# A change to a kernel

A Trainium2 kernel in Tile. Each change is traced through the code before it is run; then its result is given, and at the end why.

## The inputs

From the reference program:

~~~python
D_MODEL = 1024
BATCH = 1
SEQ = 1024
DEPTH = 2
DEC_BATCH = 8
DEC_SEQ = 4
PAST_LEN = 8192
PAGE_SIZE = 128
N_META = 16
N_EVEN = (DEPTH + 1) // 2
N_ODD = DEPTH // 2
H_A = 4
DK_A = 128
DV_A = 128
H_B = 4
DK_B = 64
DV_B = 128
GLA_RANK = 16
GLA_TAU = 16.0
LA_CHUNK = 32
D_INNER = 2 * D_MODEL
HEAD_P = 64
H_C = D_INNER // HEAD_P
D_STATE = 128
N_GROUPS = 4
D_CONV = 4
CONV_DIM = D_INNER + 2 * N_GROUPS * D_STATE
SSD_CHUNK = 64
D_FF = -(-8 * D_MODEL // (3 * 256)) * 256
EPS = 1e-6
IN_EVEN = 2 * H_A * DK_A + 2 * H_A * DV_A + 2 * H_B * DK_B + 2 * H_B * DV_B + GLA_RANK
OUT_EVEN = H_A * DV_A + H_B * DV_B
IN_ODD = D_INNER + CONV_DIM + H_C
kernel_name = 'hybrid_hgrn2_gla_mamba2_step'
~~~

The reference program's inputs, by name, type and shape:

~~~text
x_prompt: float32 [1, 1024, 1024]
x_sample: float32 [8, 4, 1024]
state_hgrn: float32 [1, 8, 4, 128, 128]
state_gla: float32 [1, 8, 4, 64, 128]
state_ssm: float32 [1, 8, 32, 64, 128]
state_conv: float32 [1, 8, 3, 3072]
meta_tokens: float32 [16, 1024]
hgrn_gamma: float32 [3, 512]
norm_mix_pre: float32 [2, 1024]
norm_mix_post: float32 [2, 1024]
norm_ffn_pre: float32 [2, 1024]
norm_ffn_post: float32 [2, 1024]
ev_w_in: float32 [1, 1024, 3600]
ev_w_alpha_up: float32 [1, 16, 256]
ev_b_alpha: float32 [1, 256]
ev_norm_a: float32 [1, 128]
ev_norm_b: float32 [1, 128]
ev_w_out: float32 [1, 1024, 1024]
od_w_in: float32 [1, 1024, 5152]
od_conv_w: float32 [1, 4, 3072]
od_conv_b: float32 [1, 3072]
od_dt_bias: float32 [1, 32]
od_a_log: float32 [1, 32]
od_d_skip: float32 [1, 32]
od_norm: float32 [1, 2048]
od_w_out: float32 [1, 2048, 1024]
ffn_w_gate: float32 [2, 1024, 2816]
ffn_w_up: float32 [2, 1024, 2816]
ffn_w_down: float32 [2, 2816, 1024]
~~~

## The kernel

This version passes the check below. Parts that the changes do not touch are left out, as marked.

~~~python
from contextlib import ExitStack
import numpy as np
import concourse.bass as bass
import concourse.bacc as bacc
import concourse.tile as tile
from concourse import mybir
from concourse.bass_utils import run_bass_kernel_spmd
F32 = mybir.dt.float32
F32R = mybir.dt.float32r
AF = mybir.ActivationFunctionType
ALU = mybir.AluOpType
PSUM = bass.MemoryType.PSUM
DRAM = bass.MemoryType.DRAM
P = 128
T = 1072
KD = 8
BLKS = ((0, 304), (304, 384), (688, 384))
EPS = 1e-6
EXPMAX = 4.0e18
SAMPLES = {t: (t - 1,) for t in range(1, 9)}
STRIPS = 29
STRIP = 1072
class Weights:
    def __init__(self, core, seq):
        self.core, self.seq = core, seq
        self.pos, self.done = 0, 0
        self.ready = {}
        self.reserve = 0
        self.raw = {}
        self.rpos = 0
    def _load(self):
        c = self.core
        r = c.raw_p.tile([P, 1024], F32, tag="raw", name="raw")
        c.nc.sync.dma_start(out=r, in_=self.seq[self.rpos])
        self.raw[self.rpos] = r
        self.rpos += 1
    def pump(self, limit):
        c = self.core
        while self.done < len(self.seq) and self.done - self.pos < limit and len(c.free) >= 2 + self.reserve:
            while self.rpos < len(self.seq) and self.rpos <= self.done:
                self._load()
            r = self.raw.pop(self.done)
            hi, lo = c.strip(F32R, "wh"), c.strip(F32R, "wl")
            c.nc.scalar.activation(out=hi.t[:, :1024], in_=r, func=AF.Copy)
            c.nc.vector.tensor_tensor(out=lo.t[:, :1024], in0=r, in1=hi.t[:, :1024].bitcast(F32), op=ALU.subtract)
            self.ready[self.done] = (hi, lo)
            self.done += 1
            if self.rpos < len(self.seq) and self.rpos <= self.done:
                self._load()
    def take(self, n):
        out = []
        for _ in range(n):
            if self.pos not in self.ready:
                self.pos_need()
            out.append(self.ready.pop(self.pos))
            self.pos += 1
        return out
    def pos_need(self):
        while len(self.core.free) < 2:
            self.core.D.force()
        keep, self.reserve = self.reserve, 0
        self.pump(1)
        self.reserve = keep
class Strip:
    def __init__(self, core, i, dt, name):
        self.i = i
        self.t = core.arena.tile([P, STRIP], dt, tag=f"s{i}", name=name)
class Core:
    def __init__(self, ctx, tc, I, O):
        self.tc, self.nc = tc, tc.nc
        self.I, self.O = I, O
        E = ctx.enter_context
        self.const = E(tc.tile_pool(name="const", bufs=1))
        self.arena = E(tc.tile_pool(name="arena", bufs=1))
        self.raw_p = E(tc.tile_pool(name="rawp", bufs=2))
        self.tmp_p = E(tc.tile_pool(name="tmp", bufs=10))
        self.ev = E(tc.tile_pool(name="ev", bufs=2))
        self.ps_p = E(tc.tile_pool(name="ps", bufs=1, space=PSUM))
        self.dram = E(tc.tile_pool(name="dram", bufs=1, space=DRAM))
        self.free = list(range(STRIPS))
        self.xh = self.const.tile([P, KD, T], F32R, name="xh")
        self.xl = self.const.tile([P, KD, T], F32R, name="xl")
        self.ones = self.const.tile([P, P], F32, name="ones")
        self.nc.gpsimd.memset(self.ones, 1.0 / 1024)
        self.eps = self.const.tile([P, 2], F32, name="eps")
        self.nc.gpsimd.memset(self.eps[:, 0:1], EPS)
        self.nc.gpsimd.memset(self.eps[:, 1:2], 4 * EPS)
        self.oh = self.dram.tile([P, 16, T], F32, name="oh")
        self.ol = self.dram.tile([P, 16, T], F32, name="ol")
        self.psn = self.rsn = 0
    def constants(self):
        self.nw = self.load_const("nw", [P, 8, KD])
        self.ident = self.load_const("ident", [P, P])
        self.mask_c = self.load_const("mask_c", [P, P], mybir.dt.int32)
        self.mask_f = self.load_const("mask_f", [P, P], mybir.dt.int32)
        self.mask_s = self.load_const("mask_s", [48, 48], mybir.dt.int32)
        self.onehot = self.load_const("onehot", [96, 8])
    def load_const(self, name, shape, dt=F32):
        t = self.const.tile(shape, dt, name="c_" + name)
        self.nc.sync.dma_start(out=t, in_=self.I[name])
        return t
    def strip(self, dt, name):
        while not self.free:
            self.D.force()
        i = self.free.pop(0)
        return Strip(self, i, dt, name)
    def drop(self, *ss):
        for s in ss:
            self.free.append(s.i)
    def tmp(self, n=384, dt=F32):
        t = self.tmp_p.tile([P, 384], dt, tag="t", name="t")
        return t[:, :n]
    def ps(self, n=512):
        tags = ["mm0", "mm1", "mm2", "kt", "sc", "a0", "a1", "o"][:self.nps]
        tag = tags[self.psn % len(tags)]
        self.psn += 1
        return self.ps_p.tile([P, 512], F32, tag=tag, name="ps")[:, :n]
    nps = 8
    tables = False
    def mm3(self, out, w, x, first, last):
        nc = self.nc
        (wh, wl), (xh, xl) = w, x
        nc.tensor.matmul(out, lhsT=wh, rhs=xh, start=first, stop=False)
        nc.tensor.matmul(out, lhsT=wl, rhs=xh, start=False, stop=False)
        nc.tensor.matmul(out, lhsT=wh, rhs=xl, start=False, stop=last)
    def proj(self, unit, b):
        c0, n = BLKS[b]
        ps = self.ps(n)
        hi, lo = unit
        for k in range(KD):
            s = slice(k * P, (k + 1) * P)
            self.mm3(ps, (hi.t[:, s], lo.t[:, s]),
                     (self.xh[:, k, c0:c0 + n], self.xl[:, k, c0:c0 + n]), k == 0, k == KD - 1)
        return ps
    def split(self, src, hi, lo):
        self.nc.scalar.activation(out=hi, in_=src, func=AF.Copy)
        self.nc.vector.tensor_tensor(out=lo, in0=src, in1=hi.bitcast(F32), op=ALU.subtract)
# ... lines 138 to 152 left out
    def lnexp(self, after=None):
        p = self.nc.scalar.preload_act_table_set("natural_log_exp_and_others")
        if after is None:
            self.tc.keep_in_program_order(p)
        else:
            self.tc.add_manual_dep(p.ins, after.ins.name, mybir.DependencyInfo(
                mybir.DependencyClass.NoSync, mybir.DependencyReason.DATA), reason="lnexp")
    def sumsq(self, acc, c0, n):
        nc = self.nc
        ss = self.tmp(n)
        nc.scalar.activation(out=ss, in_=acc[0].t[:, c0:c0 + n], func=AF.Square)
        for k in range(1, KD):
            sq = self.tmp(n)
            nc.scalar.activation(out=sq, in_=acc[k].t[:, c0:c0 + n], func=AF.Square)
            nc.vector.tensor_tensor(out=ss, in0=ss, in1=sq, op=ALU.add)
            yield
        self.ss = ss
    def prenorm(self, acc, b, w):
        nc = self.nc
        c0, n = BLKS[b]
        yield from self.sumsq(acc, c0, n)
        r = self.rstd(self.ss, n)
        yield
        for k in range(KD):
            xn = self.tmp(n)
            nc.vector.scalar_tensor_tensor(out=xn, in0=acc[k].t[:, c0:c0 + n], scalar=self.nw[:, w, k:k + 1],
                                           in1=r, op0=ALU.mult, op1=ALU.mult)
            self.split(xn, self.xh[:, k, c0:c0 + n], self.xl[:, k, c0:c0 + n])
            yield
    def postnorm(self, acc, b, w, src, dst):
        nc = self.nc
        c0, n = BLKS[b]
# ... lines 185 to 196 left out
    def ffn_gu(self, units, hid, b):
        nc = self.nc
        self.D.need(("xn", b))
        c0, n = BLKS[b]
        for i in range(len(units) // 2):
# ... lines 202 to 209 left out
            yield
    def kblock(self, units, src, acc, b, first):
        nc = self.nc
        c0, n = BLKS[b]
        for m0 in range(0, KD, KBW):
# ... lines 215 to 222 left out
            for m, ps in zip(ms, pss):
                a = acc[m].t[:, c0:c0 + n]
                if first:
                    nc.scalar.activation(out=a, in_=ps, func=AF.Copy)
                else:
                    nc.vector.tensor_tensor(out=a, in0=a, in1=ps, op=ALU.add)
                yield
    def ffn(self, W, side, order=(0, 1, 2)):
        self.tables = True
        acc = None
        for g, m in enumerate(FFG):
# ... lines 234 to 237 left out
            if g + 1 < len(FFG):
# ... lines 239 to 249 left out
                for b in range(3):
                    for _ in self.kblock(dn, hid, acc, b, g == 0):
                        yield
                    W.pump(2 + 2 * b)
            else:
                dn = W.take(m)
                for b in order:
# ... lines 257 to 264 left out
        W.pump(4)
    def spill(self, kt, b, src):
        c0, n = BLKS[b]
        hi, lo = self.tmp(n, F32R), self.tmp(n, F32R)
        self.split(src, hi, lo)
        self.nc.sync.dma_start(out=self.oh[:, kt, c0:c0 + n], in_=hi.bitcast(F32))
        self.nc.sync.dma_start(out=self.ol[:, kt, c0:c0 + n], in_=lo.bitcast(F32))
    def fetch(self, k0, b):
        c0, n = BLKS[b]
        for h in range(0, KD, 4):
            for dst, src in ((self.xh, self.oh), (self.xl, self.ol)):
                self.nc.sync.dma_start(out=dst[:, h:h + 4, c0:c0 + n].bitcast(F32), in_=src[:, k0 + h:k0 + h + 4, c0:c0 + n])
    def sigmoid(self, ps, n):
        nc = self.nc
        s = self.tmp(n)
        nc.scalar.activation(out=s, in_=ps, func=AF.Exp, scale=-1.0)
        nc.vector.tensor_scalar(out=s, in0=s, scalar1=EXPMAX, scalar2=None, op0=ALU.min)
        nc.scalar.activation(out=s, in_=s, func=AF.Ln, bias=1.0)
        nc.scalar.activation(out=s, in_=s, func=AF.Exp, scale=-1.0)
        return s
    def stack(self, dst, src, lo):
        nc = self.nc
        hi = 96 - 32 * lo
        nc.scalar.activation(out=dst[0:32], in_=src[0:32], func=AF.Copy)
        nc.scalar.activation(out=dst[hi:hi + 32], in_=src[0:32], func=AF.Copy)
        nc.vector.tensor_tensor(out=dst[32 * lo:32 * lo + 32], in0=src[0:32], in1=dst[0:32].bitcast(F32), op=ALU.subtract)
    def even_setup(self):
        nc, I = self.nc, self.I
        self.rm = self.strip(F32, "rm")
        nc.sync.dma_start(out=self.rm.t, in_=I["rm_even"])
        self.small = self.ev.tile
        gam = self.ev.tile([P, 3, 4], F32, name="gam", bufs=1)
        nc.sync.dma_start(out=gam, in_=I["gam"])
        mx = self.ev.tile([P, 4], F32, name="gmx", bufs=1)
        nc.vector.tensor_tensor(out=mx, in0=gam[:, 0, :], in1=gam[:, 1, :], op=ALU.max)
        nc.vector.tensor_tensor(out=mx, in0=mx, in1=gam[:, 2, :], op=ALU.max)
        nc.vector.tensor_tensor(out=gam, in0=gam, in1=mx.unsqueeze(1).to_broadcast([P, 3, 4]), op=ALU.subtract)
        nc.scalar.activation(out=gam, in_=gam, func=AF.Exp)
        sm = self.ev.tile([P, 4], F32, name="gsm", bufs=1)
        nc.vector.tensor_tensor(out=sm, in0=gam[:, 0, :], in1=gam[:, 1, :], op=ALU.add)
        nc.vector.tensor_tensor(out=sm, in0=sm, in1=gam[:, 2, :], op=ALU.add)
        nc.vector.reciprocal(out=sm, in_=sm)
        self.lb = self.ev.tile([P, 4], F32, name="lb", bufs=1)
        self.oml = self.ev.tile([P, 4], F32, name="oml", bufs=1)
        nc.vector.tensor_tensor(out=self.lb, in0=gam[:, 0, :], in1=sm, op=ALU.mult)
        nc.vector.tensor_scalar(out=self.oml, in0=self.lb, scalar1=-1.0, scalar2=1.0, op0=ALU.mult, op1=ALU.add)
        self.balpha = self.ev.tile([P, 2], F32, name="balpha", bufs=1)
        nc.sync.dma_start(out=self.balpha, in_=I["balpha"])
        self.wup = self.ev.tile([16, 256], F32, name="wup", bufs=1)
        nc.sync.dma_start(out=self.wup, in_=I["wup"])
        self.hnorm = self.ev.tile([P, 2], F32, name="hnorm", bufs=1)
        nc.sync.dma_start(out=self.hnorm, in_=I["hnorm"])
        self.inv128 = self.ev.tile([P, P], F32, name="inv128", bufs=1)
        nc.gpsimd.memset(self.inv128, 1.0 / 128)
        self.m0 = self.ev.tile([48, 2, 48], F32, name="m0", bufs=1)
        nc.gpsimd.memset(self.m0, 0.0)
        self.mi = self.ki = self.si = 0
    def scan_setup(self):
        self.mring = self.strip(F32, "mring")
        self.nc.gpsimd.memset(self.mring.t[:, :1024], 0.0)
        self.wa = self.strip(F32, "wa")
        self.wc = self.strip(F32, "wc")
        self.kvs = [self.strip(F32R, "kvs") for _ in range(2)]
    def even_units(self):
        I = self.I
        u = lambda n, a, b: [I[n][j] for j in range(a, b)]
        s = u("ev_f", 0, 2) + u("ev_v", 0, 2) + u("ev_q", 0, 2)
        s += u("ev_f", 2, 4) + u("ev_v", 2, 4) + u("ev_q", 2, 4)
        s += u("ev_g", 0, 2) + u("ev_al", 0, 1) + u("ev_kb", 0, 1) + u("ev_vb", 0, 2) + u("ev_qb", 0, 1)
        s += u("ev_g", 2, 4) + u("ev_kb", 1, 2) + u("ev_vb", 2, 4) + u("ev_qb", 1, 2)
        s += u("ev_gb", 0, 4) + u("ev_out", 0, 8)
        return s
    def new_pair(self, i):
        pr = type("Pair", (), {})()
        pr.i, pr.gla = i, i >= 2
        pr.nk = 1 if pr.gla else 2
        pr.done = 0
        pr.E, pr.K, pr.q, pr.v = [], [], [], []
        pr.d1 = self.ev.tile([P, pr.nk, 17], F32, name="d1")
        pr.d2 = self.ev.tile([P, pr.nk, 17], F32, name="d2")
        pr.es = self.ev.tile([P, pr.nk, 17], F32, name="es")
        pr.ess = self.ev.tile([P, pr.nk, 8], F32, name="ess", bufs=4)
        pr.scale = 1.0 / 16 if pr.gla else 1.0
        self.nc.gpsimd.memset(pr.d1, 0.0)
        return pr
    def decay(self, pr, i, b):
        nc = self.nc
        c0, n = BLKS[b]
        E = pr.E[i].t[:, c0:c0 + n]
        nc.vector.tensor_tensor_scan(out=E, data0=self.rm.t[:, c0:c0 + n], data1=E, initial=0.0,
                                     op0=ALU.mult, op1=ALU.add)
        p0 = 48 if b == 0 else 0
        nch = (n - p0) // 64
        ch = (c0 + p0 - 48) // 64
        view = E[:, p0:].rearrange("p (c j) -> p c j", j=64)
        d1 = pr.d1[:, i, ch:ch + nch]
        nc.vector.tensor_copy(out=d1, in_=view[:, :, 31])
        nc.vector.tensor_tensor(out=view, in0=view, in1=d1.unsqueeze(2).to_broadcast([P, nch, 64]), op=ALU.subtract)
        nc.vector.tensor_copy(out=pr.d2[:, i, 1 + ch:1 + ch + nch], in_=view[:, :, 63])
        if b == 0:
            nc.vector.tensor_copy(out=pr.d2[:, i, 0:1], in_=E[:, 47:48])
            nc.scalar.activation(out=pr.ess[:, i, :], in_=E[:, 3:32:4], func=AF.Exp, scale=pr.scale)
        if b == 2:
            nc.vector.tensor_tensor(out=pr.es[:, i, :], in0=pr.d1[:, i, :], in1=pr.d2[:, i, :], op=ALU.add)
            nc.scalar.activation(out=pr.es[:, i, :], in_=pr.es[:, i, :], func=AF.Exp, scale=pr.scale)
        K = pr.K[i].t[:, c0:c0 + n]
        if pr.gla:
            nc.scalar.activation(out=K, in_=E, func=AF.Exp, scale=-pr.scale)
        else:
            t = self.tmp(n)
            nc.scalar.activation(out=t, in_=E, func=AF.Exp, scale=-1.0)
            nc.vector.tensor_tensor(out=K, in0=K, in1=t, op=ALU.mult)
        nc.scalar.activation(out=E, in_=E, func=AF.Exp, scale=pr.scale)
    def ev_f(self, pr, i, b, ps):
        nc = self.nc
        c0, n = BLKS[b]
        if b == 0:
            pr.E.append(self.strip(F32, "E"))
            pr.K.append(self.strip(F32, "K"))
            pr.q.append(pr.E[i])
        h = 2 * pr.i + i
        E, K = pr.E[i].t[:, c0:c0 + n], pr.K[i].t[:, c0:c0 + n]
        f = self.sigmoid(ps, n)
        nc.vector.tensor_scalar(out=f, in0=f, scalar1=self.oml[:, h:h + 1], scalar2=self.lb[:, h:h + 1],
                                op0=ALU.mult, op1=ALU.add)
        nc.vector.tensor_scalar(out=K, in0=f, scalar1=-1.0, scalar2=1.0, op0=ALU.mult, op1=ALU.add)
        nc.scalar.activation(out=E, in_=f, func=AF.Ln)
        self.decay(pr, i, b)
    def ev_alow(self, b, ps):
        c0, n = BLKS[b]
        if b == 0:
            self.alow = self.strip(F32, "alow")
        self.nc.scalar.activation(out=self.alow.t[:16, c0:c0 + n], in_=ps[:16], func=AF.Copy)
    def ev_alpha(self, pr, b):
        nc = self.nc
        c0, n = BLKS[b]
        if b == 0:
            pr.E.append(self.strip(F32, "E"))
            pr.K.append(self.strip(F32, "K"))
        j = pr.i - 2
        ps = self.ps(n)
        nc.tensor.matmul(ps, lhsT=self.wup[:, j * P:(j + 1) * P], rhs=self.alow.t[:16, c0:c0 + n], start=True, stop=True)
        u, a = self.tmp(n), self.tmp(n)
        nc.vector.tensor_scalar(out=u, in0=ps, scalar1=self.balpha[:, j:j + 1], scalar2=None, op0=ALU.add)
        nc.vector.scalar_tensor_tensor(out=a, in0=u, scalar=-1.0, in1=u, op0=ALU.mult, op1=ALU.min)
        nc.scalar.activation(out=a, in_=a, func=AF.Exp)
        nc.scalar.activation(out=a, in_=a, func=AF.Ln, bias=1.0)
        nc.vector.scalar_tensor_tensor(out=pr.E[0].t[:, c0:c0 + n], in0=u, scalar=0.0, in1=a,
                                       op0=ALU.min, op1=ALU.subtract)
        self.decay(pr, 0, b)
    def ev_k(self, pr, b, ps):
        c0, n = BLKS[b]
        K = pr.K[0].t[:, c0:c0 + n]
        self.nc.vector.tensor_tensor(out=K, in0=ps, in1=K, op=ALU.mult)
    def ev_q(self, pr, i, b, ps):
        nc = self.nc
        c0, n = BLKS[b]
        if not pr.gla:
            E = pr.E[i].t[:, c0:c0 + n]
            nc.vector.tensor_tensor(out=E, in0=ps, in1=E, op=ALU.mult)
            return
        if b == 0:
            pr.q = [self.strip(F32, "q0"), self.strip(F32, "q1")]
            nc.gpsimd.memset(pr.q[0].t[64:], 0.0)
            nc.gpsimd.memset(pr.q[1].t[:64], 0.0)
        for e in range(2):
            r = slice(64 * e, 64 * e + 64)
            nc.vector.scalar_tensor_tensor(out=pr.q[e].t[r, c0:c0 + n], in0=ps[r], scalar=0.125,
                                           in1=pr.E[0].t[r, c0:c0 + n], op0=ALU.mult, op1=ALU.mult)
    def proj_v(self, pr, units, b):
        nc = self.nc
        if b == 0:
            pr.v = [self.strip(F32, "v") for _ in range(3)]
        for t in ((0, 1, 2), (3, 4, 5), (6, 7, 8))[b]:
            c0 = 0 if t == 0 else 48 + P * (t - 1)
            ps = self.ps(256)
            for k in range(KD):
                hi, lo = units[k // 4]
                s = slice((k % 4) * 256, (k % 4) * 256 + 256)
                xh, xl = self.xh[:, k, c0:c0 + P], self.xl[:, k, c0:c0 + P]
                nc.tensor.matmul(ps, lhsT=xh, rhs=hi.t[:, s], start=k == 0, stop=False)
                nc.tensor.matmul(ps, lhsT=xh, rhs=lo.t[:, s], start=False, stop=False)
                nc.tensor.matmul(ps, lhsT=xl, rhs=hi.t[:, s], start=False, stop=k == KD - 1)
            nc.scalar.activation(out=self.vt(pr, t), in_=ps, func=AF.Copy)
            yield
    def vt(self, pr, t):
        return pr.v[t // 4].t[:, (t % 4) * 256:(t % 4) * 256 + 256]
    def bank(self, tag):
        return self.ps_p.tile([P, 512], F32, tag=tag, name="b_" + tag)
    def rstd_small(self, ss, n, inv):
        nc = self.nc
        v = self.ev.tile([P, n], F32, name="rs_v")
        r = self.ev.tile([P, n], F32, name="rs_r")
        u = self.ev.tile([P, n], F32, name="rs_u")
        nc.vector.tensor_scalar(out=v, in0=ss, scalar1=inv, scalar2=EPS, op0=ALU.mult, op1=ALU.add)
        nc.scalar.activation(out=r, in_=v, func=AF.Ln)
        nc.scalar.activation(out=r, in_=r, func=AF.Exp, scale=-0.5)
        nc.vector.tensor_tensor(out=u, in0=r, in1=r, op=ALU.mult)
        nc.vector.tensor_tensor(out=u, in0=u, in1=v, op=ALU.mult)
# ... lines 464 to 466 left out
    def gscan(self, pr):
        nc, I, O = self.nc, self.I, self.O
        nk, q, K = pr.nk, pr.q, pr.K
        kx = lambda e: min(e, nk - 1)
        st_in, st_out, pr_out = (("gl_in", "gl_s", "gl_p") if pr.gla else ("hg_in", "hg_s", "hg_p"))
        f0 = (pr.i - 2) if pr.gla else 2 * pr.i
        v0 = self.vt(pr, 0)
        kTs, Ms, Ss, obs = {}, {}, {}, {}
        def rows(e, kT):
            if pr.gla:
                return slice(64 * e, 64 * e + 64), kT[:, 64 * e:64 * e + 64]
            return slice(0, P), kT[:, e * P:(e + 1) * P]
        def keys(t):
            c0, w = self.tile_cols(t)
            kT = self.kslot()
            b = self.bank("kt")
            for i in range(nk):
                nc.tensor.transpose(b[:w, i * P:(i + 1) * P], K[i].t[:, c0:c0 + w], self.ident)
            nc.scalar.activation(out=kT[:w, :nk * P], in_=b[:w, :nk * P], func=AF.Copy)
            return kT
        def meta():
# ... lines 488 to 490 left out
            self.stack(vs, v0, 2)
            bm = self.bank("a0")
            S = self.sslot(nk)
            for e in range(2):
                r0, kk = rows(e, kT)
                cm = bm[r0, kx(e) * P:(kx(e) + 1) * P]
                nc.tensor.matmul(cm, lhsT=kk[32:48], rhs=v0[32:48, e * P:(e + 1) * P], start=True, stop=True)
            nc.vector.tensor_tensor(out=S, in0=bm[:, :nk * P].rearrange("p (i d) -> p i d", i=nk),
                                    in1=pr.es[:, :, 0:1].to_broadcast([P, nk, P]), op=ALU.mult)
            Ss[0] = [S]
        def samples():
            st = []
            for i in range(nk):
                st.append(self.strip(F32, "st"))
                nc.sync.dma_start(out=st[i].t[:, :1024], in_=I[st_in][:, f0 + i])
            b = self.bank("sc")
            for e in range(2):
                nc.tensor.matmul(b[:48, e * 48:(e + 1) * 48], lhsT=K[kx(e)].t[:, :48], rhs=q[e].t[:, :48],
                                 start=True, stop=True)
            nc.vector.copy_predicated(out=self.m0, mask=self.mask_s.unsqueeze(1).to_broadcast([48, 2, 48]),
                                      data=b[:48, :96].rearrange("p (e i) -> p e i", e=2))
            yield
            bo = self.bank("o")
            for e in range(2):
                o = bo[:, e * 48:(e + 1) * 48]
                nc.tensor.matmul(o, lhsT=v0[:48, e * P:(e + 1) * P], rhs=self.m0[:, e, :], start=True, stop=False,
                                 skip_group_check=True)
                for s in range(8):
                    nc.tensor.matmul(o[:, 4 * s:4 * s + 4], lhsT=st[kx(e)].t[:, s * P:(s + 1) * P],
                                     rhs=q[e].t[:, 4 * s:4 * s + 4], start=False, stop=s == 7, skip_group_check=True)
            sq = self.tmp(96)
            nc.scalar.activation(out=sq, in_=bo[:, :96], func=AF.Square)
# ... lines 523 to 529 left out
        def score(t):
            c0, w = self.tile_cols(t)
            cs = slice(c0, c0 + P)
            kTs[t] = keys(t)
            b = self.bank("sc")
            for e in range(2):
                nc.tensor.matmul(b[:, e * P:(e + 1) * P], lhsT=K[kx(e)].t[:, cs], rhs=q[e].t[:, cs], start=True, stop=True)
            M = self.mring.t[:, self.mi * 256:self.mi * 256 + 256].rearrange("p (e i) -> p e i", e=2)
            self.mi = (self.mi + 1) % 4
            nc.vector.copy_predicated(out=M, mask=self.mask_c.unsqueeze(1).to_broadcast([P, 2, P]),
                                      data=b[:, :256].rearrange("p (e i) -> p e i", e=2))
            Ms[t] = M
        def states(t):
            kT, vt = kTs.pop(t), self.vt(pr, t)
            A = []
# ... lines 545 to 551 left out
            S = Ss[t - 1][-1]
            Ss[t] = [S]
            for c in range(2):
# ... lines 555 to 558 left out
                S = Sn
                Ss[t].append(S)
        def outs(t):
# ... lines 562 to 571 left out
            ss = self.ev.tile([P, 2], F32, name="oss")
# ... lines 573 to 580 left out
        def back(t):
            c0, w = self.tile_cols(t)
            ob = obs.pop(t)
            b = self.bank("kt")
            for e in range(2):
                nc.tensor.transpose(b[:, e * P:(e + 1) * P], ob[:, e, :], self.ident)
            for e in range(2):
                nc.scalar.activation(out=q[e].t[:, c0:c0 + P], in_=b[:, e * P:(e + 1) * P], func=AF.Copy)
# ... lines 589 to 604 left out
        pr.done = 8
# ... lines 606 to 611 left out
    def kst(self, pr):
        t = self.kvs[pr.i // 2].t
        o = (pr.i % 2) * 512
        return t[:, o:o + pr.nk * P], t[:, o + 256:o + 512]
    def even_samples(self, prs):
        nc, I, O = self.nc, self.I, self.O
        vm = self.strip(F32R, "vm")
        st = self.strip(F32, "st")
        for pr in prs:
            st_in, st_out = ("gl_in", "gl_s") if pr.gla else ("hg_in", "hg_s")
            ks, vs = self.kst(pr)
            for e in range(2):
# ... lines 624 to 640 left out
                nc.vector.tensor_tensor(out=s3, in0=s3, in1=pr.ess[r0, i, :].unsqueeze(2).to_broadcast(
                    [r0.stop - r0.start, 8, P]), op=ALU.mult)
                if e == 1 or not pr.gla:
                    nc.sync.dma_start(out=O[st_out][:, f], in_=st.t[:, :1024])
                yield
        self.drop(vm, st, *self.kvs)
    def kslot(self):
        self.ki = (self.ki + 1) % 4
        return self.wa.t[:, self.ki * 256:self.ki * 256 + 256]
    def oslot(self):
        return self.tmp(256).rearrange("p (e d) -> p e d", e=2)
    def sslot(self, nk):
        self.si = (self.si + 1) % 4
        return self.wc.t[:, self.si * 256:self.si * 256 + nk * P].rearrange("p (e d) -> p e d", e=nk)
    def ev_g(self, pr, e, b, ps):
        c0, n = BLKS[b]
        of = self.sigmoid(ps, n)
        self.nc.vector.tensor_tensor(out=of, in0=ps, in1=of, op=ALU.mult)
        w = self.hnorm[:, 1:2] if pr.gla else self.hnorm[:, 0:1]
        self.nc.vector.scalar_tensor_tensor(out=of, in0=pr.q[e].t[:, c0:c0 + n], scalar=w, in1=of,
                                            op0=ALU.mult, op1=ALU.mult)
        self.spill(2 * pr.i + e, b, of)
        if b == 2:
            self.drop(pr.q[e])
    @staticmethod
    def until(scan, pr, b):
        while pr.done < (2, 5, 8)[b]:
            next(scan)
            yield
    def even(self, W, side):
        D = self.D
# ... lines 672 to 674 left out
        prs = [None] * 4
        def cols(fn, unit):
            for b in range(3):
                ps = self.proj(unit, b)
                fn(b, ps)
                yield
        def f_v(pr):
            for i in range(2):
                u, = W.take(1)
                yield from cols(lambda b, ps: self.ev_f(pr, i, b, ps), u)
                self.drop(*u)
                W.pump(2)
            yield from v_only(pr)
        def v_only(pr):
            us = W.take(2)
            W.pump(1)
            for b in range(3):
                yield from self.proj_v(pr, us, b)
            for u in us:
                self.drop(*u)
            W.pump(2)
        def simple(fn):
            u, = W.take(1)
            W.pump(1)
            yield from cols(fn, u)
            self.drop(*u)
            W.pump(2)
        pr = prs[0] = self.new_pair(0)
        us = W.take(START)
        for b in range(3):
            D.need(("xn", b))
            for i in range(2):
                self.ev_f(pr, i, b, self.proj(us[i], b))
                yield
            yield from self.proj_v(pr, us[2:], b)
            for i in range(START - 4):
                self.ev_q(pr, i, b, self.proj(us[4 + i], b))
                yield
        for u in us:
            self.drop(*u)
        self.scan_setup()
        W.pump(2)
        for i in range(START - 4, 2):
            yield from simple(lambda b, ps: self.ev_q(pr, i, b, ps))
        self.nps = 3
        D.add(self.gscan(pr), RATE[0], ("scan", 0))
        pr = prs[1] = self.new_pair(1)
        yield from f_v(pr)
        for i in range(2):
            yield from simple(lambda b, ps: self.ev_q(pr, i, b, ps))
        D.need(("scan", 0))
        D.add(self.gscan(pr), RATE[0], ("scan", 1))
        for e in range(2):
            yield from simple(lambda b, ps: self.ev_g(prs[0], e, b, ps))
        yield from simple(lambda b, ps: self.ev_alow(b, ps))
        pr = prs[2] = self.new_pair(2)
        for b in range(3):
            self.ev_alpha(pr, b)
        yield from simple(lambda b, ps: self.ev_k(pr, b, ps))
        yield from v_only(pr)
        yield from simple(lambda b, ps: self.ev_q(pr, 0, b, ps))
        D.need(("scan", 1))
        D.add(self.gscan(pr), RATE[1], ("scan", 2))
        for e in range(2):
            yield from simple(lambda b, ps: self.ev_g(prs[1], e, b, ps))
        pr = prs[3] = self.new_pair(3)
        for b in range(3):
            self.ev_alpha(pr, b)
        self.drop(self.alow)
        yield from simple(lambda b, ps: self.ev_k(pr, b, ps))
        yield from v_only(pr)
        yield from simple(lambda b, ps: self.ev_q(pr, 0, b, ps))
        D.need(("scan", 2))
        scan = self.gscan(pr)
# ... lines 749 to 752 left out
        for b in range(3):
            for j in range(4):
                ps = self.proj(us[j], b)
                if j == 2:
                    D.need(("out", b))
                self.ev_g(prs[2 + j // 2], j % 2, b, ps)
                yield
            self.fetch(0, b)
# ... lines 761 to 768 left out
        for b in range(3):
            c0, n = BLKS[b]
            for m in range(KD):
                ps = self.proj(us[m], b)
                self.nc.scalar.activation(out=acc[m].t[:, c0:c0 + n], in_=ps, func=AF.Copy)
                yield
            side(b, acc)
# ... lines 776 to 780 left out
    def odd_units(self):
        I = self.I
        u = lambda n, a, b: [I[n][j] for j in range(a, b)]
        x = lambda g: u("od_x", 4 * g, 4 * g + 4) + u("od_x", 16 + g, 17 + g) + u("od_x", 20 + g, 21 + g)
        z = lambda g: u("od_z", 4 * g, 4 * g + 4)
        s = x(0)[:ODD0] + u("od_dt", 0, 1) + x(0)[ODD0:] + z(0)
        for g in range(1, 4):
            s += x(g) + z(g)
        return s + [I["od_out"][h, m] for h in range(2) for m in range(8)]
    def odd_setup(self):
        nc, I = self.nc, self.I
        od = self.ev.tile
        def load(name, shape):
            t = od(shape, F32, name="o_" + name, bufs=1)
            nc.sync.dma_start(out=t, in_=I[name])
            return t
        self.convw = load("convw", [P, 24, 5])
# ... lines 798 to 803 left out
        nc.vector.tensor_scalar(out=self.aneg, in0=self.aneg, scalar1=-1.0, scalar2=None, op0=ALU.mult)
        self.inv512 = od([P, P], F32, name="inv512", bufs=1)
        nc.gpsimd.memset(self.inv512, 1.0 / 512)
        self.m0o = od([48, 48], F32, name="m0o", bufs=1)
        nc.gpsimd.memset(self.m0o, 0.0)
        self.cum_d = self.dram.tile([32, T], F32, name="cum_d")
        self.tok = self.strip(F32, "tok")
# ... lines 811 to 813 left out
        self.cbr = self.strip(F32, "cbr")
        nc.gpsimd.memset(self.cbr.t[:, :256], 0.0)
        self.ci = self.cbi = 0
    def dt_in(self, b, ps):
        nc = self.nc
        c0, n = BLKS[b]
# ... lines 820 to 858 left out
    @staticmethod
    def tile_cols(t):
        return (0, 48) if t == 0 else (48 + P * (t - 1), P)
    def conv_in(self, gr, j, b, ps):
        nc = self.nc
        c0, n = BLKS[b]
# ... lines 865 to 885 left out
        for out, src in ((x.t[:, :32].rearrange("p (s k) -> p s k", s=8), lambda k: win[:, :, k:k + 4]),
                         (x.t[:, 32:], lambda k: cv.t[:, k:k + 1040])):
# ... lines 888 to 898 left out
    def new_group(self, g):
        gr = type("Group", (), {})()
        gr.g, gr.X, gr.cv, gr.win = g, [None] * 6, [None] * 6, [None] * 6
        k = g % 2
        v = self.cvm.t
        gr.cin = v[:, 336 + 144 * k:480 + 144 * k].rearrange("p (j c) -> p j c", j=6)
        gr.cos = v[:, 624 + 144 * k:768 + 144 * k].rearrange("p (j c) -> p j c", j=6)
        gr.cop = v[:, 912 + 18 * k:930 + 18 * k].rearrange("p (j c) -> p j c", j=6)
        for a, f, c in ((0, 4 * g, 4), (4, 16 + g, 1), (5, 20 + g, 1)):
            self.nc.sync.dma_start(out=gr.cin[:, a:a + c], in_=self.I["cv_in"][:, f:f + c])
        return gr
    def od_z(self, g, i, b, ps):
        c0, n = BLKS[b]
        z = self.tmp(n)
        self.nc.scalar.activation(out=z, in_=ps, func=AF.Tanh, scale=0.5)
        self.nc.vector.scalar_tensor_tensor(out=z, in0=z, scalar=1.0, in1=ps, op0=ALU.add, op1=ALU.mult)
        self.nc.sync.dma_start(out=self.z_d[:, 4 * g + i, c0:c0 + n], in_=z)
    def sscan(self, gr):
        nc, I, O = self.nc, self.I, self.O
# ... lines 918 to 925 left out
        S = [None]
        def prep(t):
# ... lines 928 to 930 left out
            M = self.cbs[self.cbi].t[:, :8 * w].rearrange("p (h i) -> p h i", h=8)
# ... lines 932 to 946 left out
            BT = self.cbr.t[:, 256 + P * self.ci:384 + P * self.ci] if t else BT0
# ... lines 948 to 951 left out
            cd = self.ev.tile([P, 8, ns], F32, name=f"cd{ns}", bufs=2 if t else 4)
            if t == 0:
                gr.cd = cd
            if t:
                E = v4(self.ek.t[:, (t % 2) * 512:(t % 2) * 512 + 512], w)
# ... lines 957 to 960 left out
            else:
                E = v4(E0, 32)
# ... lines 963 to 972 left out
        def intra(t, w):
            M, x = st[t][:2]
            by = self.bank("a0")
            yi = v4(by[:, :4 * w], w)
            for h in range(8):
                r = slice(64 * (h % 2), 64 * (h % 2) + 64)
                nc.tensor.matmul(yi[r, h // 2], lhsT=x[:w, h * 64:h * 64 + 64], rhs=M[:w, h], start=True, stop=True)
            return yi
# ... lines 981 to 994 left out
        def sample(s):
            E = st[0][5]
            S0 = self.spx.t[:, (s % 2) * 512:(s % 2) * 512 + 512]
            nc.sync.dma_start(out=S0, in_=I["ss_in"][:, s, 512 * g:512 * g + 512])
            bi = self.bank("a1")
            yx = v4(bi[:, :16], 4)
            for p in range(4):
                nc.tensor.matmul(yx[:, p], lhsT=S0[:, p * P:(p + 1) * P], rhs=Cm.t[:, 4 * s:4 * s + 4], start=True, stop=True)
            nc.vector.tensor_tensor(out=v4(y0, 32)[:, :, 4 * s:4 * s + 4], in0=yx, in1=E[:, :, 4 * s:4 * s + 4], op=ALU.mult)
            if s == 7:
                for p in range(4):
                    nc.vector.tensor_tensor(out=X[p].t[:, :32], in0=X[p].t[:, :32], in1=v4(y0, 32)[:, p], op=ALU.add)
# ... lines 1007 to 1043 left out
    def bst(self, g):
        return self.bxs[2].t[:, g * P:(g + 1) * P], self.bxs[g // 2].t[:, (g % 2) * 512:(g % 2) * 512 + 512]
    def odd_samples(self, grs):
        nc, I, O = self.nc, self.I, self.O
# ... lines 1048 to 1066 left out
    def sgate(self, gr):
        nc = self.nc
        g, X = gr.g, gr.X[:4]
        Z = [s.t for s in (self.wks[1], self.cbs[2], self.cbs[1], self.spx)]
# ... lines 1071 to 1101 left out
    def odd(self, W, side):
        D = self.D
# ... lines 1104 to 1107 left out
        self.z_d = self.dram.tile([P, 16, T], F32, name="z_d")
        grs = [None] * 4
        def simple(fn):
            u, = W.take(1)
            W.pump(1)
            for b in range(3):
                ps = self.proj(u, b)
                fn(b, ps)
                yield
            self.drop(*u)
            W.pump(2)
# ... lines 1119 to 1152 left out
        def first_half(m, b, ps):
            c0, n = BLKS[b]
            self.nc.scalar.activation(out=acc[m].t[:, c0:c0 + n], in_=ps, func=AF.Copy)
        for m in range(KD - 3):
            acc.append(self.strip(F32, f"acc{m}"))
            yield from simple(lambda b, ps: first_half(m, b, ps))
        D.need(("gate", 3))
        self.drop(self.tok, self.cvm, self.cbr, self.st2, self.ek, self.spx, self.t0s, *self.wks, *self.cbs)
# ... lines 1161 to 1174 left out
        for b in range(3):
            c0, n = BLKS[b]
            for m in range(KD):
                ps = self.proj(us[m], b)
# ... lines 1179 to 1187 left out
    def ffn_units(self, l):
        I = self.I
        s = []
        j = 0
        for m in FFG:
            for i in range(j, j + m):
                s += [I[f"wg{l}"][i], I[f"wu{l}"][i]]
            s += [I[f"wd{l}"][i] for i in range(j, j + m)]
            j += m
        return s
OP = 0
LAST = (1, 2, 0)
KBW = 4
FFG = (3, 1) + (2,) * 9
ODD0 = 5
NPS = 8
START = 6
RATE = [1.0, 0.8, 1.5, 1.5, 1.5, 7.0, 6.0, 0.4, 2.0]
class Driver:
    def __init__(self):
        self.sides = []
    def add(self, gen, rate, key=None):
        self.sides.append([gen, rate, 0.0, key])
    def step(self):
        if self.sides:
            s = self.sides[0]
            s[2] += s[1]
            while s[2] >= 1:
                s[2] -= 1
                try:
                    next(s[0])
                except StopIteration:
                    self.sides.pop(0)
                    break
    def run(self, main):
        for _ in main:
            self.step()
    def force(self):
        assert self.sides, "out of storage"
        try:
            next(self.sides[0][0])
        except StopIteration:
            self.sides.pop(0)
    def need(self, key):
        if any(s[3] == key for s in self.sides):
            while True:
                s = self.sides.pop(0)
                for _ in s[0]:
                    pass
                if s[3] == key:
                    break
    def drain(self):
        for s in self.sides:
            for _ in s[0]:
                pass
        self.sides = []
def cols(w):
    k, n = w.shape
    return np.ascontiguousarray(w.reshape(8, P, n // P, P).transpose(2, 1, 0, 3).reshape(n // P, P, 1024))
def vcols(w):
    k, n = w.shape
    return np.ascontiguousarray(w.reshape(2, 4, P, n // 256, 256).transpose(3, 0, 2, 1, 4).reshape(-1, P, 1024))
def pad(w):
    return np.concatenate([w, np.zeros((w.shape[0], P - w.shape[1]), w.dtype)], 1)
def fm(v):
    v = np.asarray(v)
    return np.ascontiguousarray(np.moveaxis(v.reshape(v.shape[:-1] + (-1, P)), -1, 0))
def layout(i):
    i = {k: np.asarray(v) for k, v in i.items()}
    x = np.concatenate([i["x_sample"].reshape(32, 1024), i["meta_tokens"], i["x_prompt"][0]], 0)
    o = {}
    o["xT"] = np.ascontiguousarray(x.T.reshape(KD, P, T).transpose(1, 0, 2))
    o["nw"] = np.ascontiguousarray(np.stack(
        [fm(i[n][l]) for l in range(2) for n in ("norm_mix_pre", "norm_mix_post", "norm_ffn_pre", "norm_ffn_post")], 1))
    w = i["ev_w_in"][0]
    o["ev_q"], o["ev_f"], o["ev_v"], o["ev_g"] = cols(w[:, :512]), cols(w[:, 512:1024]), vcols(w[:, 1024:1536]), cols(w[:, 1536:2048])
    o["ev_qb"], o["ev_kb"], o["ev_vb"], o["ev_gb"] = cols(w[:, 2048:2304]), cols(w[:, 2304:2560]), vcols(w[:, 2560:3072]), cols(w[:, 3072:3584])
    o["ev_al"] = cols(pad(w[:, 3584:]))
    o["ev_out"] = cols(i["ev_w_out"][0])
    o["wup"] = i["ev_w_alpha_up"][0]
    o["balpha"] = fm(i["ev_b_alpha"][0])
    o["gam"] = fm(i["hgrn_gamma"])
    o["hnorm"] = np.ascontiguousarray(np.stack([i["ev_norm_a"][0], i["ev_norm_b"][0]], 1))
    o["hg_in"] = np.ascontiguousarray(i["state_hgrn"][0].transpose(2, 1, 0, 3).reshape(P, 4, 1024))
    o["gl_in"] = np.ascontiguousarray(i["state_gla"][0].reshape(8, 2, P, P).transpose(2, 1, 0, 3).reshape(P, 2, 1024))
    w = i["od_w_in"][0]
    o["od_z"], o["od_x"], o["od_dt"] = cols(w[:, :2048]), cols(w[:, 2048:5120]), cols(np.tile(w[:, 5120:], (1, 4)))
    o["od_out"] = np.stack([cols(i["od_w_out"][0][h * 1024:(h + 1) * 1024]) for h in range(2)])
    o["convw"] = np.ascontiguousarray(np.concatenate([fm(i["od_conv_w"][0]), fm(i["od_conv_b"][0])[:, None]], 1).transpose(0, 2, 1))
    o["cv_in"] = np.ascontiguousarray(fm(i["state_conv"][0]).transpose(0, 3, 1, 2).reshape(P, 24, 24))
    o["ss_in"] = np.ascontiguousarray(i["state_ssm"][0].reshape(8, 2048, P).transpose(2, 0, 1))
    o["dtb"] = np.tile(i["od_dt_bias"][0], 3)[:, None]
    o["alog"] = np.tile(i["od_a_log"][0], 3)[:, None]
    o["dskip"] = fm(np.repeat(i["od_d_skip"][0], 64))
    o["odn"] = fm(i["od_norm"][0])
    for l in range(2):
        o[f"wg{l}"], o[f"wu{l}"] = cols(i["ffn_w_gate"][l]), cols(i["ffn_w_up"][l])
        o[f"wd{l}"] = np.ascontiguousarray(i["ffn_w_down"][l].reshape(-1, P, 1024))
    o["ident"] = np.eye(P, dtype=np.float32)
    t = np.arange(P)
    causal = t[:, None] <= t[None, :]
# ... lines 1289 to 1292 left out
    o["onehot"] = np.tile(seg[:32, None] == np.arange(8), (3, 1)).astype(np.float32)
# ... lines 1294 to 1296 left out
    o["rm_even"] = np.tile(r, (P, 1))
# ... lines 1298 to 1302 left out
OUTS = dict(y=(P, KD, T), hg_p=(P, 4, P), gl_p=(P, 2, P), ss_p=(P, 2048), cv_p=(P, 24, 3),
            hg_s=(P, 4, 1024), gl_s=(P, 2, 1024), ss_s=(P, 8, 2048), cv_s=(P, 24, 24))
def results(r):
    c = np.ascontiguousarray
    y = r["y"].transpose(2, 1, 0).reshape(T, 1024)
    gl = lambda a, n: a.reshape(2, 64, 2, n, P).transpose(3, 2, 0, 1, 4).reshape(1, n, 4, 64, P)
    return (c(y[48:])[None], c(y[:32]).reshape(8, 4, 1024),
            c(r["hg_p"].transpose(1, 0, 2))[None, None], c(gl(r["gl_p"], 1)),
            c(r["ss_p"].T).reshape(1, 1, 32, 64, P), c(r["cv_p"].transpose(2, 1, 0)).reshape(1, 1, 3, 3072),
            c(r["hg_s"].reshape(P, 4, 8, P).transpose(2, 1, 0, 3))[None], c(gl(r["gl_s"], 8)),
            c(r["ss_s"].transpose(1, 2, 0)).reshape(1, 8, 32, 64, P),
            c(r["cv_s"].reshape(P, 24, 8, 3).transpose(2, 3, 1, 0)).reshape(1, 8, 3, 3072))
BACC = dict(dynamic_dma_scratch_size=1024)
def build(tc, I, O):
    nc = tc.nc
    with ExitStack() as ctx:
        c = Core(ctx, tc, I, O)
        W = Weights(c, c.even_units() + c.ffn_units(0) + c.odd_units() + c.ffn_units(1))
        D = c.D = Driver()
        x1, x2, x3 = [c.dram.tile([P, KD, T], F32, name=f"x{j}") for j in (1, 2, 3)]
        c.lnexp()
        acc = [c.strip(F32, f"acc{k}") for k in range(KD)]
        def load_x(b):
            c0, n = BLKS[b]
            for k in range(KD):
                nc.sync.dma_start(out=acc[k].t[:, c0:c0 + n], in_=I["xT"][:, k, c0:c0 + n])
        load_x(0)
        W.pump(2)
# ... lines 1331 to 1338 left out
        def start(b):
            yield from c.prenorm(acc, b, 0)
            if b == 2:
                c.drop(*acc)
        for _ in start(1):
            pass
        D.add(start(2), RATE[6], ("xn", 2))
        def boundary(w, src, dst, last=False):
            def side(b, acc):
                def gen():
                    yield from c.postnorm(acc, b, w, src, dst)
                    if not last:
                        yield from c.prenorm(acc, b, w + 1)
                    if b == 2:
                        c.drop(*acc)
                D.add(gen(), RATE[5], ("xn", b))
            return side
# ... lines 1356 to 1360 left out
def kernel(**inputs):
    arrays = layout(inputs)
    nc = bacc.Bacc("TRN2", target_bir_lowering=False, num_devices=1, **BACC)
    I = {n: nc.dram_tensor("in_" + n, a.shape, mybir.dt.from_np(a.dtype), kind="ExternalInput").ap()
         for n, a in arrays.items()}
    O = {n: nc.dram_tensor("out_" + n, s, F32, kind="ExternalOutput").ap() for n, s in OUTS.items()}
    with tile.TileContext(nc) as tc:
        build(tc, I, O)
    r = run_bass_kernel_spmd(nc, [{"in_" + n: a for n, a in arrays.items()}], core_ids=[0])
    return results({n: np.asarray(r.results[0]["out_" + n]) for n in OUTS})
~~~

## The check

Each version is built for the chip and then run in the instruction-level simulator with its race detector on. The run must end, and the outputs must be finite and agree with the reference within bounds. A version can fail by a data race, a semaphore race, a deadlock, NaN or inf, wrong values, a read of memory that it has not written, or a refusal by the build. The simulator fills memory that was never written with NaN and refuses most reads of bytes that still belong to an earlier tile. Tile gives a tile its slot at its first write; tiles of one tag take their slots in the order in which the code first writes them, while other ready work may be reordered; a deadlock over slots is found when the kernel is built.

## Change 1, to the kernel above

~~~diff
--- before.py
+++ after.py
@@ -20,6 +20,8 @@
 SAMPLES = {t: (t - 1,) for t in range(1, 9)}
 STRIPS = 29
 STRIP = 1072
+VA = 264
+VT = ((0, 1, 2), (3, 4, 5), (6, 7, 8))
 class Weights:
     def __init__(self, core, seq):
         self.core, self.seq = core, seq
@@ -30,8 +32,9 @@
         self.rpos = 0
     def _load(self):
         c = self.core
-        r = c.raw_p.tile([P, 1024], F32, tag="raw", name="raw")
-        c.nc.sync.dma_start(out=r, in_=self.seq[self.rpos])
+        src = self.seq[self.rpos]
+        r = c.raw_p.tile([P, 4 * VA], F32, tag="raw", name="raw")[:, :src.shape[-1]]
+        c.nc.sync.dma_start(out=r, in_=src)
         self.raw[self.rpos] = r
         self.rpos += 1
     def pump(self, limit):
@@ -41,8 +44,9 @@
                 self._load()
             r = self.raw.pop(self.done)
             hi, lo = c.strip(F32R, "wh"), c.strip(F32R, "wl")
-            c.nc.scalar.activation(out=hi.t[:, :1024], in_=r, func=AF.Copy)
-            c.nc.vector.tensor_tensor(out=lo.t[:, :1024], in0=r, in1=hi.t[:, :1024].bitcast(F32), op=ALU.subtract)
+            w = r.shape[-1]
+            c.nc.scalar.activation(out=hi.t[:, :w], in_=r, func=AF.Copy)
+            c.nc.vector.tensor_tensor(out=lo.t[:, :w], in0=r, in1=hi.t[:, :w].bitcast(F32), op=ALU.subtract)
             self.ready[self.done] = (hi, lo)
             self.done += 1
             if self.rpos < len(self.seq) and self.rpos <= self.done:
@@ -310,7 +314,7 @@
         nc.vector.tensor_scalar(out=self.oml, in0=self.lb, scalar1=-1.0, scalar2=1.0, op0=ALU.mult, op1=ALU.add)
         self.balpha = self.ev.tile([P, 2], F32, name="balpha", bufs=1)
         nc.sync.dma_start(out=self.balpha, in_=I["balpha"])
-        self.wup = self.ev.tile([16, 256], F32, name="wup", bufs=1)
+        self.wup = self.ev.tile([P, 256], F32, name="wup", bufs=1)
         nc.sync.dma_start(out=self.wup, in_=I["wup"])
         self.hnorm = self.ev.tile([P, 2], F32, name="hnorm", bufs=1)
         nc.sync.dma_start(out=self.hnorm, in_=I["hnorm"])
@@ -318,6 +322,8 @@
         nc.gpsimd.memset(self.inv128, 1.0 / 128)
         self.m0 = self.ev.tile([48, 2, 48], F32, name="m0", bufs=1)
         nc.gpsimd.memset(self.m0, 0.0)
+        self.alt = self.ev.tile([P, 9 * 32], F32, name="alt", bufs=1)
+        nc.gpsimd.memset(self.alt, 0.0)
         self.mi = self.ki = self.si = 0
     def scan_setup(self):
         self.mring = self.strip(F32, "mring")
@@ -330,7 +336,7 @@
         u = lambda n, a, b: [I[n][j] for j in range(a, b)]
         s = u("ev_f", 0, 2) + u("ev_v", 0, 2) + u("ev_q", 0, 2)
         s += u("ev_f", 2, 4) + u("ev_v", 2, 4) + u("ev_q", 2, 4)
-        s += u("ev_g", 0, 2) + u("ev_al", 0, 1) + u("ev_kb", 0, 1) + u("ev_vb", 0, 2) + u("ev_qb", 0, 1)
+        s += u("ev_g", 0, 2) + u("ev_kb", 0, 1) + u("ev_vb", 0, 2) + u("ev_qb", 0, 1)
         s += u("ev_g", 2, 4) + u("ev_kb", 1, 2) + u("ev_vb", 2, 4) + u("ev_qb", 1, 2)
         s += u("ev_gb", 0, 4) + u("ev_out", 0, 8)
         return s
@@ -390,11 +396,15 @@
         nc.vector.tensor_scalar(out=K, in0=f, scalar1=-1.0, scalar2=1.0, op0=ALU.mult, op1=ALU.add)
         nc.scalar.activation(out=E, in_=f, func=AF.Ln)
         self.decay(pr, i, b)
-    def ev_alow(self, b, ps):
-        c0, n = BLKS[b]
-        if b == 0:
-            self.alow = self.strip(F32, "alow")
-        self.nc.scalar.activation(out=self.alow.t[:16, c0:c0 + n], in_=ps[:16], func=AF.Copy)
+    def ev_alow(self):
+        nc = self.nc
+        al = self.strip(F32, "alow")
+        for i in range(3):
+            w = min(4, 9 - 4 * i) * 32
+            bk = self.bank(("a0", "a1", "o")[i])
+            nc.tensor.transpose(bk[:w, :P], self.alt[:, P * i:P * i + w], self.ident)
+            nc.scalar.activation(out=al.t[:w, P * i:P * i + P], in_=bk[:w, :P], func=AF.Copy)
+        self.alow = al
     def ev_alpha(self, pr, b):
         nc = self.nc
         c0, n = BLKS[b]
@@ -403,7 +413,11 @@
             pr.K.append(self.strip(F32, "K"))
         j = pr.i - 2
         ps = self.ps(n)
-        nc.tensor.matmul(ps, lhsT=self.wup[:, j * P:(j + 1) * P], rhs=self.alow.t[:16, c0:c0 + n], start=True, stop=True)
+        for t in VT[b]:
+            o, w = self.tile_cols(t)
+            r = slice(32 * (t % 4), 32 * (t % 4) + 32)
+            nc.tensor.matmul(ps[:, o - c0:o - c0 + w], lhsT=self.wup[r, j * P:(j + 1) * P],
+                             rhs=self.alow.t[r, P * (t // 4):P * (t // 4) + w], start=True, stop=True)
         u, a = self.tmp(n), self.tmp(n)
         nc.vector.tensor_scalar(out=u, in0=ps, scalar1=self.balpha[:, j:j + 1], scalar2=None, op0=ALU.add)
         nc.vector.scalar_tensor_tensor(out=a, in0=u, scalar=-1.0, in1=u, op0=ALU.mult, op1=ALU.min)
@@ -435,17 +449,21 @@
         nc = self.nc
         if b == 0:
             pr.v = [self.strip(F32, "v") for _ in range(3)]
-        for t in ((0, 1, 2), (3, 4, 5), (6, 7, 8))[b]:
+        n = 256 if pr.gla else VA
+        for t in VT[b]:
             c0 = 0 if t == 0 else 48 + P * (t - 1)
-            ps = self.ps(256)
+            ps = self.ps(n)
             for k in range(KD):
                 hi, lo = units[k // 4]
-                s = slice((k % 4) * 256, (k % 4) * 256 + 256)
+                s = slice((k % 4) * n, (k % 4) * n + n)
                 xh, xl = self.xh[:, k, c0:c0 + P], self.xl[:, k, c0:c0 + P]
                 nc.tensor.matmul(ps, lhsT=xh, rhs=hi.t[:, s], start=k == 0, stop=False)
                 nc.tensor.matmul(ps, lhsT=xh, rhs=lo.t[:, s], start=False, stop=False)
                 nc.tensor.matmul(ps, lhsT=xl, rhs=hi.t[:, s], start=False, stop=k == KD - 1)
-            nc.scalar.activation(out=self.vt(pr, t), in_=ps, func=AF.Copy)
+            nc.scalar.activation(out=self.vt(pr, t), in_=ps[:, :256], func=AF.Copy)
+            if not pr.gla:
+                o = 32 * t + 8 * pr.i
+                nc.scalar.activation(out=self.alt[:, o:o + 8], in_=ps[:, 256:], func=AF.Copy)
             yield
     def vt(self, pr, t):
         return pr.v[t // 4].t[:, (t % 4) * 256:(t % 4) * 256 + 256]
@@ -726,7 +744,7 @@
         D.add(self.gscan(pr), RATE[0], ("scan", 1))
         for e in range(2):
             yield from simple(lambda b, ps: self.ev_g(prs[0], e, b, ps))
-        yield from simple(lambda b, ps: self.ev_alow(b, ps))
+        self.ev_alow()
         pr = prs[2] = self.new_pair(2)
         for b in range(3):
             self.ev_alpha(pr, b)
@@ -1244,11 +1262,8 @@
 def cols(w):
     k, n = w.shape
     return np.ascontiguousarray(w.reshape(8, P, n // P, P).transpose(2, 1, 0, 3).reshape(n // P, P, 1024))
-def vcols(w):
-    k, n = w.shape
-    return np.ascontiguousarray(w.reshape(2, 4, P, n // 256, 256).transpose(3, 0, 2, 1, 4).reshape(-1, P, 1024))
-def pad(w):
-    return np.concatenate([w, np.zeros((w.shape[0], P - w.shape[1]), w.dtype)], 1)
+def vcols(w, n):
+    return np.ascontiguousarray(w.reshape(2, 4, P, -1, n).transpose(3, 0, 2, 1, 4).reshape(-1, P, 4 * n))
 def fm(v):
     v = np.asarray(v)
     return np.ascontiguousarray(np.moveaxis(v.reshape(v.shape[:-1] + (-1, P)), -1, 0))
@@ -1260,11 +1275,12 @@
     o["nw"] = np.ascontiguousarray(np.stack(
         [fm(i[n][l]) for l in range(2) for n in ("norm_mix_pre", "norm_mix_post", "norm_ffn_pre", "norm_ffn_post")], 1))
     w = i["ev_w_in"][0]
-    o["ev_q"], o["ev_f"], o["ev_v"], o["ev_g"] = cols(w[:, :512]), cols(w[:, 512:1024]), vcols(w[:, 1024:1536]), cols(w[:, 1536:2048])
-    o["ev_qb"], o["ev_kb"], o["ev_vb"], o["ev_gb"] = cols(w[:, 2048:2304]), cols(w[:, 2304:2560]), vcols(w[:, 2560:3072]), cols(w[:, 3072:3584])
-    o["ev_al"] = cols(pad(w[:, 3584:]))
+    o["ev_q"], o["ev_f"], o["ev_v"], o["ev_g"] = cols(w[:, :512]), cols(w[:, 512:1024]), vcols(np.concatenate([w[:, a:b] for j in range(2) for a, b in (
+        (1024 + 256 * j, 1280 + 256 * j), (3584 + 8 * j, 3592 + 8 * j))], 1), VA), cols(w[:, 1536:2048])
+    o["ev_qb"], o["ev_kb"], o["ev_vb"], o["ev_gb"] = cols(w[:, 2048:2304]), cols(w[:, 2304:2560]), vcols(w[:, 2560:3072], 256), cols(w[:, 3072:3584])
     o["ev_out"] = cols(i["ev_w_out"][0])
-    o["wup"] = i["ev_w_alpha_up"][0]
+    w = i["ev_w_alpha_up"][0]
+    o["wup"] = np.tile(np.concatenate([w, np.zeros_like(w)]), (4, 1))
     o["balpha"] = fm(i["ev_b_alpha"][0])
     o["gam"] = fm(i["hgrn_gamma"])
     o["hnorm"] = np.ascontiguousarray(np.stack([i["ev_norm_a"][0], i["ev_norm_b"][0]], 1))
~~~

### Trace

1. The hunks in order.
- Constants `VA = 264` and `VT`, the token-tile lists per block.
- `_load`: the raw tile grows to [128, 1056], sliced to the source width.
- `pump`: the hi/lo split covers `w` columns of a strip.
- `wup` grows from [16, 256] to [128, 256].
- New `alt` [128, 288] in pool `ev`, zeroed by GpSimd.
- `even_units` loses the `ev_al` unit.
- `ev_alow`: three transposes of `alt` into banks a0, a1, o, copied into strip `alow`.
- `ev_alpha`: one K=16 matmul becomes three K=32 matmuls into column ranges of one `ps`, operands at partitions `32 * (t % 4)`.
- `proj_v`: width 264 for the non-GLA pairs; columns 256:264 go to `alt`.
- `even`: `self.ev_alow()` is called directly.
- `vcols` takes a width; `ev_v` gains 8 low-rank columns per pair; `wup` is padded and tiled.

2. Widths. `ev_v` is concatenated to 2 × 264 = 528 columns; `reshape(2, 4, P, -1, n)` gives -1 = 2, and the result is four units of [128, 1056], ordered pair, then k-half, as before. 1056 ≤ `STRIP` 1072. In `proj_v` the slice for k = 3 is 792:1056, inside the written `w` columns. `ps(264)` is 1056 bytes, inside one bank. GLA units stay 1024 wide with n = 256. The widths agree.

3. Unit count. One `simple` call and one sequence entry go together, so `W.take` stays aligned: after `ev_g` 0:2 comes `ev_kb` 0, taken by `ev_k`.

4. SBUF space, per partition. Old: `xh` and `xl` 68,608; strips 29 × 4288 = 124,352; raw 8,192; tmp 15,360; sum 216,512. Added: raw 2 × 128 = 256, `alt` 1,152; `wup` keeps 1,024 per partition. The limit is 229,376 less the 1,024 scratch, about 228,200. The printed constants and even-layer `ev` tiles add roughly 6.5 KiB, giving about 224,500 with the growth. The odd-layer `ev` tiles are partly left out, so the total cannot be closed; a refusal for space is possible and not shown.

5. Who writes `alt`? The memset covers all 288 columns. Pair 0 writes columns 32t:32t+8, pair 1 writes 32t+8:32t+16; t = 8 gives 256:264 and 264:272. Columns 32t+16:32t+32 stay zero. Both pairs finish `proj_v` in program order before `ev_alow`, and Tile tracks the dependency. Every byte read has a writer.

6. `ev_alow`. i = 0, 1: w = 128, `alt[:, 0:128]` and `[:, 128:256]`; i = 2: w = 32, `alt[:, 256:288]` into `bk[:32, :128]`. Tile t lands at `al` partitions 32(t%4), columns 128(t//4). For t = 8 the read is partitions 0:32, columns 256:384, exactly what i = 2 wrote. For t = 0, `proj_v` holds tokens 0:128 on partitions and `ev_alpha` reads the first 48 columns, tokens 0:48. `wup` rows 32j:32j+16 hold the weights in rank order and rows 32j+16:32j+32 are zero, against zero rows of `al`. The arithmetic equals the old K=16 product.

7. Can the borrowed banks a0, a1, o clash with scan 1, which is suspended as a side generator? Each `bank()` call makes a new tile under the tag with one slot. `ev_alow` writes and reads its tile with no yield in between, except that `self.strip` may force the scan before any bank is taken. If the scan held an a0, a1 or o tile across a yield and read it later, the slot would be needed twice. In the printed `meta` the a0 tile is written and read without a yield. The lines of `states`, `outs` and the scan loop are left out, so that case stays undecided.

8. Columns in `ev_alpha`. b = 0: offsets 0:48, 48:176, 176:304. b = 1 (c0 = 304): tiles start at 304, 432, 560, offsets 0, 128, 256. b = 2 (c0 = 688): 688, 816, 944, the same offsets. All n columns are written. Each matmul has `start=True, stop=True`; the Trainium skill, "PSUM — Partial Sum Buffer", states that such a flag clears the written-bits of the bank and leaves the data, and nothing accumulates here, so earlier columns survive.

9. Row positions of those matmuls. `r = slice(32 * (t % 4), 32 * (t % 4) + 32)` slices both `wup` and `alow`. b = 0: start partitions 0, 32, 64. b = 1: 96, 0, 32. b = 2: 64, 96, 0. The Trainium skill, "TensorE: Matmul & The Clock Gate", states that the row tile follows the operands' start partition, that 0, 32, 64 and 96 are the allowed positions, and that K=32 matmuls in distinct row groups run concurrently, starting a few nanoseconds apart. The operands are legal, and the three matmuls of one call are three different row tiles.

10. Are they kept apart? All three write `ps`, a single tile from `self.ps(n)`, hence one bank, on all 128 partitions (M = 128), hence all four quadrants. The page cited in step 8 states that different row tiles may not access one bank at the same time, that software must synchronise them, and that two such TensorE writes into one bank and quadrant raise the collision error even though matmuls issue in order. The loop issues the three back to back with disjoint column ranges. Tile gives two TensorE instructions queue order only, which does not suffice across row tiles. No other engine's instruction on `ps` lies between them: the first reader, `tensor_scalar(out=u, in0=ps, ...)`, comes after all three. In the passing code the row-offset matmuls differ: `meta` uses rows 32:48 for both of its matmuls, and the old `ev_alpha` wrote the bank once. The first conflict is pair 2, b = 0, t = 0 (rows 0:32) against t = 1 (rows 32:64), a PSUM bank conflict.

11. Remaining places. `self.drop(self.alow)` still follows pair 3's `ev_alpha` calls. The removed `simple` took two `W.pump` calls with it; `pos_need` loads on demand. The new ScalarE copy out of `ps[:, 256:]` follows the `vt` copy on the same engine, both reading after the group's `stop`.

12. Weighing. Values and written bytes hold (steps 2, 5, 6, 8). A space refusal (step 4) or a slot cycle (step 7) would be met earlier, at the build, but neither follows from the printed lines. The conflict of step 10 follows from them and is present on every schedule, in all six `ev_alpha` calls. The forecast is a build that succeeds and a race report on the `ps` bank between matmuls of different row tiles.

Verdict before the run: it fails with a data race (chance of passing: 14 in 100).

### Result

The version failed with a data race.

~~~text
PsumBankConflict: PSUM bank conflict (core 0): PE WRITE(ps_2555) and the earlier PE WRITE(ps_2555) both use PSUM bank 2, partitions 0-31, and nothing orders them: the earlier instruction is PE instruction #1356 and engine PE is only synchronized with PE instructions through #1352. PSUM collision: two Tensor Engine matmuls from different row tiles (stationary operands at SBUF partitions 0 and 32, tiling mode 32x128) write the same PSUM bank quadrant (partitions 0-127 and 0-127) without ordering. The PE array runs different row tiles of one tiling mode concurrently; on trn2 this is NRT error 1004 (PSUM_COLLISION) at 4 or more fp32 columns per matmul and silently wrong sums at 1-2 columns.
Prior Instruction I-2556 :  PE Matmult wait:S[Activation_49]>=295 out=[dt.float32@ps_2555_set:[[512, 128], [1, 48]]] in=[dt.float32@alow_2538_set:[[1072, 32], [1, 48]], dt.float32@wup_149_set:[[256, 32], [1, 128]]] start_tensor_calc=True stop_tensor_calc=True tile_size=(32, 128) tile_position=(0, 0) 
Current Instruction I-2557 :  PE Matmult out=[dt.float32@ps_2555_set+48:[[512, 128], [1, 128]]] in=[dt.float32@alow_2538_set+34304:[[1072, 32], [1, 128]], dt.float32@wup_149_set+8192:[[256, 32], [1, 128]]] start_tensor_calc=True stop_tensor_calc=True tile_size=(32, 128) tile_position=(32, 0) 
~~~

## Trying a fix

Step 10 found this. I-2556 and I-2557 are the t = 0 and t = 1 matmuls of `ev_alpha`, b = 0: both write `ps_2555`, bank 2, from row tiles (0, 0) and (32, 0). Keeping every tile's low-rank rows at partitions 0:32 permits one matmul per block.

~~~diff
--- before.py
+++ after.py
@@ -401,8 +401,13 @@
         al = self.strip(F32, "alow")
         for i in range(3):
-            w = min(4, 9 - 4 * i) * 32
             bk = self.bank(("a0", "a1", "o")[i])
-            nc.tensor.transpose(bk[:w, :P], self.alt[:, P * i:P * i + w], self.ident)
-            nc.scalar.activation(out=al.t[:w, P * i:P * i + P], in_=bk[:w, :P], func=AF.Copy)
+            ts = range(4 * i, min(4 * i + 4, 9))
+            for t in ts:
+                s = P * (t % 4)
+                nc.tensor.transpose(bk[:32, s:s + P], self.alt[:, 32 * t:32 * t + 32], self.ident)
+            for t in ts:
+                o, w = self.tile_cols(t)
+                s = P * (t % 4)
+                nc.scalar.activation(out=al.t[:32, o:o + w], in_=bk[:32, s:s + w], func=AF.Copy)
         self.alow = al
     def ev_alpha(self, pr, b):
@@ -414,9 +419,5 @@
         j = pr.i - 2
         ps = self.ps(n)
-        for t in VT[b]:
-            o, w = self.tile_cols(t)
-            r = slice(32 * (t % 4), 32 * (t % 4) + 32)
-            nc.tensor.matmul(ps[:, o - c0:o - c0 + w], lhsT=self.wup[r, j * P:(j + 1) * P],
-                             rhs=self.alow.t[r, P * (t // 4):P * (t // 4) + w], start=True, stop=True)
+        nc.tensor.matmul(ps, lhsT=self.wup[:32, j * P:(j + 1) * P], rhs=self.alow.t[:32, c0:c0 + n], start=True, stop=True)
         u, a = self.tmp(n), self.tmp(n)
         nc.vector.tensor_scalar(out=u, in0=ps, scalar1=self.balpha[:, j:j + 1], scalar2=None, op0=ALU.add)
~~~

Each `ev_alpha` call writes its bank once, from partitions 0:32. The nine transposes all contract over 128 partitions, so they share one row tile; at most four fill a bank's 512 columns. The copies cover 0:48 and then eight ranges of 128, up to 1072. Space and the order of bank tags are unchanged. The remaining risk is a later fault that the first one hid, in values or in the interplay with the suspended scan; the build already passed. Chance of passing: 90 in 100.

The patched version passed the check.

The run confirms that one `ev_alpha` matmul per block passes, outputs included; the patched version was not run on a chip. The patch cures the fault and adds no wait. It keeps the low-rank columns in `ev_v` and gives up the three packed transposes and copies for nine of each. Rows 32:128 of `wup`, and its tiling in `layout`, are now unread and could go; no further row-tile conflict was reported.

## Why change 1 failed

The rule that decides the case is in the message and in the Trainium skill, "PSUM — Partial Sum Buffer": TensorE writes from different row tiles of one tiling mode must not meet in one bank and quadrant without synchronisation, and disjoint columns do not help. Before the change, each block's bank was written by a single matmul. A chip would be harmed: the skill page reports error 1004 from 4 fp32 columns per matmul, and these write 48 and 128 (not run on a chip).

The trace in hindsight. Step 10 decided it, resting on the row positions of step 9; both hold, and step 10 named the reported pair.

Steps 4 and 7 rested on left-out lines and were left open. The message comes from the simulator, so the build had succeeded: there was no refusal for space and no slot cycle over a0, a1 and o. The patched version keeps the same banks. The packed layout of step 6 never reached an output check; the patched version's outputs bear out the widths, the writers of `alt` and the zero-row product, in its own layout. The trace named no second fault, and the passing run shows none.

To carry over. When several small-K matmuls write one PSUM bank, as when one matmul is split over column ranges, list the operands' start partition for each. If the start partitions differ, the matmuls are different row tiles. Where they are of one tiling mode and write the same quadrant of the bank, they need separate banks, one common start partition, or a wait or an explicit drain between them, whatever their columns.
